# A change to a kernel

A Trainium2 kernel in raw Bass. Each change is traced through the code before it is run; then its result is given, and at the end why.

## The inputs

From the reference program:

~~~python
D_MODEL = 1024
BATCH = 1
SEQ = 512
DEPTH = 1
MEM_LEN = 256
RMS_EPS = 1e-6
RW_HEADS = 8
RW_HEAD_DIM = 64
RW_WIDTH = RW_HEADS * RW_HEAD_DIM
DECAY_LORA = 64
AAA_LORA = 64
LNX_EPS = 64e-5
L2_EPS = 1e-12
SW_HEADS = 8
SW_KV_HEADS = 2
SW_GROUP = SW_HEADS // SW_KV_HEADS
SW_HEAD_DIM = 64
SW_WIDTH = SW_HEADS * SW_HEAD_DIM
SW_KV_WIDTH = SW_KV_HEADS * SW_HEAD_DIM
WINDOW = 128
BLOCK = 128
ROPE_THETA = 10000.0
NEG_INF = -1e30
X_HEADS = 4
X_HEAD_DIM = 128
X_WIDTH = X_HEADS * X_HEAD_DIM
N_BRANCHES = 3
IN_SPLITS = (RW_WIDTH, RW_WIDTH, RW_WIDTH, DECAY_LORA, AAA_LORA, RW_WIDTH,
             SW_WIDTH, SW_KV_WIDTH, SW_KV_WIDTH, SW_WIDTH,
             X_WIDTH, X_WIDTH,
             N_BRANCHES * D_MODEL)
IN_WIDTH = sum(IN_SPLITS)
N_MEM = 256
A_HEADS = 8
HEAD_DIM = 64
A_WIDTH = A_HEADS * HEAD_DIM
IDX_HEADS = 4
IDX_DIM = 64
TOPK_MAX = 256
Q_BLOCK = 128
B_GROUPS = 8
B_WIDTH = D_MODEL - A_WIDTH
CONV_B_WIDTH = 31
MIX_WIDTH = A_WIDTH + B_WIDTH
D_FF = 2816
def setup_inputs(seed=0):
    out = dict(first_inputs(seed))
    for name, value in second_inputs(seed + 1).items():
        if name != "x":
            out[name + "_2"] = value
    return out
def setup_inputs(seed=0):
    import zlib
    import numpy as np
    out = dict(_drawn_inputs(seed))
    spreads = {}
    factors = {'mem_norm_g': 8.0,
     'w2': 3.443,
     'a0': 2.819,
     'k_k': 3.345,
     'lnx_g': 2.698,
     'lnx_b': 8.0,
     'q_norm_g': 8.0,
     'k_norm_g': 8.0,
     'sinks': 8.0,
     'xq_norm_g': 8.0,
     'xk_norm_g': 8.0,
     'norm_mix_g_2': 3.431,
     'conv_b_b_2': 3.574,
     'ln_b_g_2': 5.698,
     'ln_b_b_2': 7.142,
     'norm_cross_g_2': 8.0,
     'norm_mem_g_2': 8.0,
     'norm_ffn_g_2': 3.988,
     'ffn_conv_b_2': 6.032,
     'norm_final_g_2': 2.952}
    for name, (base, spread) in spreads.items():
        noise = np.random.default_rng([zlib.crc32(name.encode()), seed]).standard_normal(out[name].shape)
        drawn = base * np.exp(spread * noise) if base else spread * noise
        out[name] = __import__('jax').numpy.asarray(drawn.astype(out[name].dtype))
    for name, factor in factors.items():
        out[name] = (out[name] * factor).astype(out[name].dtype)
    return out
~~~

## The kernel

This version passes the check below. Parts that the changes do not touch are left out, as marked.

~~~python
import math
from contextlib import ExitStack
import numpy as np
import concourse.bass as bass
from concourse import mybir
P = 128
T = 512
NT = T // P
D = 1024
KD = D // P
M = 256
HD = 64
# ... lines 13 to 20 left out
MASKED = -1e30
TAKEN = -3.3e38
EXP_HALF = math.exp(-0.5)
LN_SHIFT = 30
# ... lines 25 to 49 left out
    row, col = i[:, None], i[None, :]
# ... lines 51 to 85 left out
    after = np.where(col > row, MASKED, 0.0)
# ... lines 87 to 92 left out
        self.sem, self.n = sem, 0
# ... lines 94 to 96 left out
def build(nc, xt, memt, mem2t, weights, cols_d, cst_d, wa2_d, pos_d, pos2_d, out_d):
# ... lines 98 to 102 left out
    ADD, SUB, MUL, MAX, MIN = ALU.add, ALU.subtract, ALU.mult, ALU.max, ALU.min
    with ExitStack() as ctx:
        def sb(name, shape, dt=f32):
            return ctx.enter_context(nc.sbuf_tensor(name, shape, dt))
# ... lines 107 to 114 left out
        trig = sb("trig", [P, 2, T])
# ... lines 116 to 122 stand in the diff
            n = int(np.prod(shape))
            a = arena[:, top[0]:top[0] + n]
            top[0] += n
            assert top[0] <= ARENA, (top, shape)
            names = "abc"[:len(shape)]
            if len(shape) == 1:
                return a
            return a.rearrange(f"p ({' '.join(names)}) -> p {' '.join(names)}",
                               **{m: s for m, s in zip(names[1:], shape[1:])})
        ya, yb, yc = take(4, T), take(4, T), take(4, T)
        r, k, v = take(4, T), take(4, T), take(4, T)
        kk, bb = take(4, T), take(4, T)
        bonus = take(4, T)
        mem = take(KD, M)
        memq = mem.rearrange("p a b -> p (a b)").rearrange("p (a b) -> p a b", a=4)
        arena2 = top[0]
        wa2 = bonus[:, 3, :]
        xq, km, vm = take(4, T), take(4, M), take(2, T)
        skd, sv = take(2, T), take(NT, P)
        SP, PT = take(4, T), take(2, T)
# ... lines 143 to 150 stand in the diff
        bT, kT, vT = take(T), take(T), take(T)
# ... lines 152 to 159 left out
        late = take(2, T)
# ... lines 161 to 188 left out
        bank = [ctx.enter_context(nc.psum_tensor(f"bank{i}", [P, T], f32)) for i in range(2)]
# ... lines 190 to 193 left out
        def col(name, i=0, n=1, of=cols):
            o, m = COLS[name]
            assert i + n <= m
            return of[:, o + i:o + i + n]
        def con(name, i=0, n=P):
            o, m = CST[name]
            return cst[:, o + i * n:o + (i + 1) * n]
# ... lines 201 to 204 left out
        cst_in, cols_in, wa2_in, pos_in, pos2_in, mem_in, mem2_in, out_done = (signal(n) for n in (
            "cst_in", "cols_in", "wa2_in", "pos_in", "pos2_in", "mem_in", "mem2_in", "out_done"))
        dense_done = signal("dense_done")
        dense_act, dense_dve = signal("dense_read_by_act"), signal("dense_read_by_dve")
        v_done, v_read = signal("vbank_done"), signal("vbank_read")
        a_done, a_read = signal("abank_done"), signal("abank_read")
        o_done, o_read = signal("obank_done"), signal("obank_read")
        act_chain, dve_chain, pool_chain = signal("act_chain"), signal("dve_chain"), signal("pool_chain")
        halves, trig_ready = signal("halves"), signal("trig_ready")
        square_ready, total_ready = signal("square_ready"), signal("total_ready")
        sq_ready, rinv_ready, norm_applied = signal("sq_ready"), signal("rinv_ready"), signal("norm_applied")
        raw_ready, raw_used = signal("raw_ready"), signal("raw_used")
        lora_ready, decay_ready, exps_ready, head_done, rk_ready = (signal(n) for n in (
            "lora_ready", "decay_ready", "exps_ready", "head_done", "rk_ready"))
        th_ready, silu_done = signal("th_ready"), signal("silu_done")
        rope_in, rope_done = signal("rope_in"), signal("rope_done")
        bias_ready, exp_done, p_ready, pt_ready = (signal(n) for n in ("bias_ready", "exp_done", "p_ready", "pt_ready"))
# ... lines 222 to 233 left out
        sin_ready, decay_th, u_zero = (signal(n) for n in ("sin_ready", "decay_th", "u_zero"))
# ... lines 235 to 240 left out
        def stage(name, *kinds):
# ... lines 242 to 252 stand in the diff
        stage("index", V8, V8, A8, A8)
# ... lines 254 to 262 left out
        def through(stage_, n):
            done = 0
            while done < len(stage_) and 2 * n >= sum(b for _, b in stage_[:done + 1]):
                done += 1
# ... lines 267 to 281 stand in the diff
        source += range(FRONT + 8 * KD, OUT2_CONV)
# ... lines 283 to 313 left out
        def memory_jobs():
            jobs = []
            for hd in range(4):
                for j in range(2):
                    score = [[(xq[:, hd, tok(2 * j + u_)], km[:, hd, :])] for u_ in range(2)]
                    pv = [(lambda o: o[:, 0:2 * P],
                           [(vm[:, s, tok(hd)], lambda pt, s=s: pt[:, 2 * s * P:2 * (s + 1) * P]) for s in range(2)])]
                    dst = yc[:, hd, tok(j, 2 * P)]
                    jobs.append((M, P ** -0.5, score, None, None, pv, lambda o: o[:, 0:2 * P], dst, dst))
            return jobs
# ... lines 324 to 339 left out
        def cross_jobs():
            jobs = []
            for hd in range(4):
                for j in range(2):
# ... lines 344 to 347 left out
                    jobs.append((M, (2 * P) ** -0.5, score, None, None, pv,
# ... lines 349 to 355 stand in the diff
            return 1, 1, 1
        def sparse_fills(i):
            return (1, 1, 1) if i < 18 else (1, 0, 1)
        def issued(fills, i):
            return sum(sum(fills(k)) for k in range(i + 1))
        block = ctx.enter_context(nc.Block())
        @block.tensor
        def _(pe):
            mm = nc.tensor.matmul
            bufs = {"att": (SP, PT), "sq": kk, "lo": sq}
# ... lines 366 to 372 stand in the diff
                state["block"] += 1
# ... lines 374 to 394 left out
            def dense(src, kt=KD, n=T):
                for _ in dense_pairs([src[:, c, :] for c in range(kt)], n):
                    pass
            def dense_normed():
                o = dense_bank()
                for c in range(KD):
                    state["h"] += 1
                    pe.wait_ge(h_ready.sem, state["h"])
# ... lines 403 to 414 left out
            def stream(list_of_srcs):
                for srcs in list_of_srcs:
                    yield from dense_pairs(srcs)
            def fill(work, pairs=1):
                for _ in range(pairs):
                    next(work, None)
            def finish(work):
                for _ in work:
                    pass
            def dense_tokens_pairs(src, tiles, n=P):
                o = dense_bank()
                w = [weight() for _ in range(KD)]
                for t in range(tiles):
                    for c in range(KD):
                        last = mm(o[:, t * n:(t + 1) * n], src[:, c, tok(t)], w[c][:, 0:n], start=c == 0, stop=c == KD - 1)
                        if t == tiles - 1 and c == KD - 1:
                            end_group(last)
                        if c % 4 == 3:
                            yield
            def dense_tokens(src, tiles, n=P):
                for _ in dense_tokens_pairs(src, tiles, n):
                    pass
# ... lines 437 to 447 left out
            def take_pair(kind):
                _, _, read = rings[kind]
                n = state[kind]
                state[kind] += 2
# ... lines 452 to 464 stand in the diff
                state["total"] += 1
                pe.wait_ge(total_ready.sem, state["total"])
                single("a", con("ones"), slot(0))
            def single(kind, lhsT, rhs, n=T):
# ... lines 469 to 480 stand in the diff
# ... lines 481 to 485 left out
                    if 2 <= i <= n + 1:
# ... lines 487 to 489 left out
                        pe.wait_ge(p_ready.sem, att["p"])
# ... lines 491 to 498 left out
                    if i >= 3:
                        pv = jobs[i - 3][5]
                        att["pt"] += 1
                        pe.wait_ge(pt_ready.sem, att["pt"])
                        o = take_bank("o")
                        pt = bufs["att"][1][:, (att["pt"] - 1) % 2]
                        for view, parts in pv:
                            for s, (vs, ps) in enumerate(parts):
# ... lines 507 to 512 stand in the diff
            norm_sums(con("ones"), 1, KD)
            pe.wait_ge(norm_applied.sem, 1)
            for n in range(4):
                dense(mem, n=M)
# ... lines 517 to 565 stand in the diff
                for hb in range(2):
                    it = 2 * t + hb
                    heads = [(4 * hb + j, (4 * hb + j) // 2, 64 * (j % 2)) for j in range(4)]
                    def gram(o, slot_, lhs, rhs):
                        done = []
# ... lines 571 to 596 left out
# ... lines 597 to 603 stand in the diff
# ... lines 604 to 606 left out
                    for l in range(1, 6):
# ... lines 608 to 614 left out
                        if l == 1:
                            pe.wait_ge(gram_ready.sem, 3 * it + 2)
# ... lines 617 to 621 left out
                        pe.wait_ge(xt_ready.sem, n_ml + it)
# ... lines 623 to 631 left out
                    pe.wait_ge(xt_ready.sem, n_ml + it + 1)
# ... lines 633 to 639 stand in the diff
# ... lines 640 to 658 left out
                    for c in range(2):
# ... lines 660 to 662 left out
                        for j, (hd, i, p0) in enumerate(heads):
                            q0 = (c * 2 + j // 2) * HD
# ... lines 665 to 671 stand in the diff
# ... lines 672 to 696 left out
            bufs["lo"] = sq
# ... lines 698 to 704 stand in the diff
            for j in range(8):
                if j == 0:
                    pe.wait_ge(merged_ready.sem, 8)
# ... lines 708 to 714 stand in the diff
# ... lines 715 to 722 left out
            pe.wait_ge(rope_done.sem, 6 + 3)
# ... lines 724 to 730 left out
            pe.wait_ge(dense_act.sem, reads("act", start["front"] + 7))
# ... lines 732 to 738 left out
            pe.wait_ge(rope_done.sem, 6 + 8)
            pe.wait_ge(norm_applied.sem, NA + 1)
# ... lines 741 to 766 left out
            pe.wait_ge(o_read.sem, state["o"])
# ... lines 768 to 778 left out
            pe.wait_ge(o_read.sem, state["o"])
# ... lines 780 to 788 left out
            pe.wait_ge(total_ready.sem, state["total"] + 1)
# ... lines 790 to 794 left out
        def _(act):
            fn = nc.scalar.activation
            bufs = {"att": (SP, PT), "sq": kk, "lo": sq}
# ... lines 798 to 804 stand in the diff
                sig.inc(ins)
                act.wait_ge(sig.sem, sig.n)
            def dense_in():
                g = mine[st["dense"]]
                act.wait_ge(dense_done.sem, g + 1)
                st["dense"] += 1
                return bank[g % 2]
            def a_in():
# ... lines 813 to 828 stand in the diff
                        do(fn(mean_square(i)[:, 0:n], o[:, 0:n], ACT.Identity, bias=eps, scale=ln_scale))
                    do(fn(slot(i)[:, 0:n], o[:, 0:n], ACT.Ln, bias=eps, scale=ln_scale), a_read)
# ... lines 831 to 836 stand in the diff
                if n >= 2:
                    act.wait_ge(silu_done.sem, n - 1)
                do(fn(dst, o[:, :], ACT.Copy, scale=0.5))
                do(fn(thz[:, n % 2], o[:, :], ACT.Tanh, scale=0.5), th_ready)
                dense_act_inc()
                st["th"] += 1
# ... lines 843 to 845 left out
            def copy_dense(dst, src, **kw):
                do(fn(dst, src, ACT.Copy, **kw), dense_act)
            def raw_tile(n):
                o = dense_in()
                if n >= 2:
                    act.wait_ge(raw_used.sem, n)
                do(fn(raw[:, n % 2, 1:T + 1], o[:, :], ACT.Copy), raw_ready)
                dense_act_inc()
# ... lines 854 to 860 left out
            def read_through(reading, stage_, pairs):
                while reading["done"] < through(stage_, pairs):
                    if stage_[reading["done"]][0] == "act":
                        reading["todo"].pop(0)()
# ... lines 865 to 871 stand in the diff
                        before[i]()
                    read_through(reading, stage_, issued(fills, i - 2))
                    if i < n:
                        nk, scale, score, mask, sinks, *_ = jobs[i]
                        st["p"] += 1
                        act.wait_ge(bias_ready.sem, st["p"])
                        s = (st["p"] - 1) % 4
# ... lines 879 to 886 stand in the diff
                            do(fn(sbuf[:, u_ * nk:(u_ + 1) * nk], raw_scores[:, u_ * nk:(u_ + 1) * nk], ACT.Exp,
# ... lines 888 to 907 left out
            act.dma_start(wa2, wa2_d).then_inc(wa2_in.sem, 16)
# ... lines 909 to 916 left out
            for n in range(4):
# ... lines 918 to 951 stand in the diff
                a_read_inc()
# ... lines 953 to 972 stand in the diff
                        for dst in (bT, aT[:, :, 0:HD], kT, vT):
# ... lines 974 to 977 left out
                    for l in range(1, 6):
# ... lines 979 to 981 left out
                        if l == 1:
# ... lines 983 to 996 stand in the diff
            bufs["lo"] = sq
# ... lines 998 to 1096 left out
        def _(dve):
            V = nc.vector
            bufs = {"att": (SP, PT), "sq": kk, "lo": sq}
# ... lines 1100 to 1107 stand in the diff
                dve.wait_ge(sig.sem, sig.n)
            def signal_now(sig):
                dve.sem_inc(sig.sem, 1)
                sig.n += 1
# ... lines 1112 to 1115 left out
            def ts1(out, a, s1, o0, sig=dve_chain):
                do(V.tensor_scalar(out, a, s1, None, o0), sig)
            def stt(out, a, s, b, o0, o1, sig=dve_chain):
                do(V.scalar_tensor_tensor(out=out, in0=a, scalar=s, in1=b, op0=o0, op1=o1), sig)
            def copy(out, a, sig=dve_chain):
                do(V.tensor_copy(out, a), sig)
            def v_in():
                st["v"] += 1
                dve.wait_ge(v_done.sem, st["v"])
                return bank[2 + (st["v"] - 1) % 2]
            def dense_in():
                g = mine[st["dense"]]
                dve.wait_ge(dense_done.sem, g + 1)
                st["dense"] += 1
                return bank[g % 2]
# ... lines 1131 to 1140 left out
            def read_through(reading, stage_, pairs):
                while reading["done"] < through(stage_, pairs):
                    f = reading["todo"].pop(0)
                    if f is not None:
                        f()
                    reading["done"] += 1
            def gated_todo(tiles):
                return [f for j in tiles for f in (None, lambda j=j: gated(j, False), None, lambda j=j: gated(j, True))]
            def add_square(i, last=KD - 1):
                st["square"] += 1
                dve.wait_ge(square_ready.sem, st["square"])
                if i:
                    tt(slot(0), slot(0), slot(i), ADD, total_ready if i == last else dve_chain)
            def rinv_in(i, n=T):
                st["rinv"] += 1
                dve.wait_ge(rinv_ready.sem, st["rinv"])
                return slot(i)[:, 0:n]
            def rinv_refined(i, n=T):
                y = rinv_in(i, n)
                t = tmp[:, 0, 0:n]
                tt(t, y, y, MUL)
                tt(t, t, mean_square(i)[:, 0:n], MUL)
                ts(t, t, -0.5, 1.5, MUL, ADD)
                tt(t, t, y, MUL)
                return t
            def angles(src, name, sig, which):
                dve.wait_ge(src.sem, 16)
                copy(tmp[:, 1], tmp[:, 0].bitcast(i32))
                if which:
                    dve.wait_ge(rope_done.sem, 6)
# ... lines 1171 to 1186 left out
            def scaled_start(dst0, dst1):
                ri = rinv_in(0)
                tt(dst0, dense_in()[:, :], ri, MUL, dense_dve)
                for i in range(KD - 1):
                    st["used"] += 1
                    dve.wait_ge(h_used.sem, st["used"])
                    tt(h[:, i, :], h[:, i, :], ri, MUL, h_ready)
                o = dense_in()
# ... lines 1195 to 1200 stand in the diff
                tt(tmp[:, 1], o[:, :], trig[:, 0], MUL, v_read)
                tt(dst, tmp[:, 0], tmp[:, 1], ADD, rope_done)
            def rope_dup(dst):
                o = v_in()
                tt(tmp[:, 0], o[:, :], trig[:, 1], MUL, v_read)
# ... lines 1206 to 1211 stand in the diff
                for i in range(n + 4):
# ... lines 1213 to 1227 left out
                                do(V.tensor_tensor_reduce(bufs["att"][0][:, s, part], o[:, part], mask, 1.0, TAKEN, ADD, MAX,
                                                          mx[:, u_:u_ + 1]), v_read if u_ == U - 1 else dve_chain)
# ... lines 1230 to 1234 left out
                    if 1 <= i <= n:
                        nk, scale, score, mask, sinks, *_ = jobs[i - 1]
                        U = len(score)
# ... lines 1238 to 1245 stand in the diff
                        do(V.reciprocal(small[:, s, 8:8 + U], den))
# ... lines 1247 to 1268 left out
            for i in range(4):
# ... lines 1270 to 1310 stand in the diff
                dve.wait_ge(cst_in.sem, 16)
# ... lines 1312 to 1319 left out
                ts(tmp[:, 0], E[5], -1.0, col("k_a", i), ADD, MUL)
# ... lines 1321 to 1337 stand in the diff
            def f4(a):
# ... lines 1339 to 1341 left out
            def v_pair():
                st["v"] += 2
                dve.wait_ge(v_done.sem, st["v"])
# ... lines 1345 to 1356 left out
            masked = tmp[:, 0, 0:4 * C].rearrange("p (j t) -> p j t", j=4)
# ... lines 1358 to 1364 stand in the diff
                    tt(g4(AB), chunk_product(o, 0), chunk4("strictC"), MUL, gram_ready)
                    if it:
                        dve.wait_ge(wu_ready.sem, it)
# ... lines 1368 to 1376 left out
                    for l in range(1, 6):
# ... lines 1378 to 1384 left out
                        if l == 1:
                            o = o_pair()
# ... lines 1387 to 1393 stand in the diff
# ... lines 1394 to 1400 left out
# ... lines 1401 to 1407 stand in the diff
# ... lines 1408 to 1415 left out
# ... lines 1416 to 1422 stand in the diff
# ... lines 1423 to 1425 left out
            for i in range(4):
                ri = rinv_in(i)
# ... lines 1428 to 1431 left out
            for j in range(8):
                dve.wait_ge(dense_act.sem, reads("act", start["gates a"] + j))
# ... lines 1434 to 1550 left out
        def _(pool):
            G = nc.gpsimd
# ... lines 1553 to 1559 stand in the diff
# ... lines 1560 to 1642 left out
    stream = np.concatenate([p.reshape(-1, P, P) for p in parts])
# ... lines 1644 to 1685 left out
~~~

## The check

Each version is built for the chip and then run in the instruction-level simulator with its race detector on. The run must end, and the outputs must be finite and agree with the reference within bounds. A version can fail by a data race, a semaphore race, a deadlock, NaN or inf, wrong values, a read of memory that it has not written, or a refusal by the build. The simulator fills memory that was never written with NaN and refuses most reads of bytes that still belong to an earlier tile.

## Change 1, to the kernel above

~~~diff
--- before.py
+++ after.py
@@ -116,7 +116,7 @@
         sq = sb("sq", [P, 4, T])
         tmp = sb("tmp", [P, 4, T])
         small = sb("small", [P, 4, 16])
-        ARENA = 31300
+        ARENA = 31812
         arena = sb("arena", [P, ARENA])
         top = [0]
         def take(*shape):
@@ -143,8 +143,9 @@
         raw = take(2, 514)
         skn = skd[:, 1, :]
         thz = take(2, T)
-        lwa = thz[:, 0]
-        E = [SP[:, 0], SP[:, 1], SP[:, 2], SP[:, 3], PT[:, 0], PT[:, 1]]
+        lwa = take(T)
+        km2 = km.rearrange("p a b -> p (a b)").rearrange("p (a b) -> p a b", a=2)
+        E = [xq[:, 0], xq[:, 1], xq[:, 2], xq[:, 3], km2[:, 0], km2[:, 1]]
         gexp = sb("gexp", [P, 4, 8])
         end_attn = top[0]
         top[0] = arena2
@@ -242,11 +243,10 @@
             start[name] = len(groups)
             groups.extend(kinds)
         A8, V8, V4 = ("act", KD), ("dve", KD), ("dve", 4)
-        EARLY, LATE = (4, 5), (0, 1, 2, 3, 6, 7)
-        stage("attention operands", *[A8] * (8 + 10 + 8))
-        stage("recurrence operands", *[A8] * 17)
-        stage("gates early", *[A8, V4, A8, V4] * len(EARLY))
-        stage("gates late", *[A8, V4, A8, V4] * len(LATE))
+        GATES = (4, 5, 0, 1, 2, 3, 6, 7)
+        stage("front operands", *[A8] * (8 + 4 + 4 + 4 + 2 + 1))
+        stage("attention fill", *[A8] * (4 + 4 + 8 + 4))
+        stage("gates", *[A8, V4, A8, V4] * len(GATES))
         stage("gates a", *[A8] * 8)
         stage("proj a", *[V4] * 8)
         stage("w_out", *[V8] * 8)
@@ -267,15 +267,19 @@
             return done
         def stage_groups(name, after):
             return groups[start[name]:start[after]]
-        RECUR = stage_groups("recurrence operands", "gates early")
-        GEARLY = stage_groups("gates early", "gates late")
+        FILL1 = stage_groups("attention fill", "gates")
         CROSSKV = [(who, n or KD) for who, n in stage_groups("cross kv", "w_out_2")]
-        GLATE = stage_groups("gates late", "gates a")
+        GATED = stage_groups("gates", "gates a")
         nblocks = sum(n for _, n in groups)
         assert nblocks == weights.shape[0] * PB, (nblocks, weights.shape)
         NPANEL = nblocks // PB
         GLU, FRONT, OUT2_CONV, OUT2 = 696, 760, 952, 984
-        source = [*range(GLU)]
+        QKV, XQ, YB, YC, YA, LWA, K_, R_, V_ = (KD * g for g in (8, 14, 18, 22, 26, 30, 31, 35, 39))
+        source = [*range(QKV), *range(XQ, YB), *range(YC, YA), *range(QKV, XQ), *range(LWA, K_),
+                  *range(YB, YC), *range(K_, R_)]
+        for i in range(4):
+            source += [*range(R_ + KD * i, R_ + KD * (i + 1)), *range(V_ + KD * i, V_ + KD * (i + 1))]
+        source += [*range(YA, LWA), *range(V_ + 4 * KD, GLU)]
         for first in (FRONT + 5 * KD, FRONT + 6 * KD, FRONT + 4 * KD, FRONT + 7 * KD, *range(GLU, GLU + 4 * KD, KD),
                       *range(FRONT, FRONT + 4 * KD, KD), *range(GLU + 4 * KD, GLU + 8 * KD, KD)):
             source += range(first, first + KD)
@@ -349,7 +353,12 @@
                                  lambda o: o[:, :].rearrange("p (c t) -> p c t", c=2),
                                  oc[:, 2 * hd:2 * hd + 2, tok(j, 2 * P)], None))
             return jobs
-        v_before = []
+        v_of_jobs = []
+        KK_AT = 13
+        DECAY_AT = (13, 16, 19, 22)
+        MIXED = [(lwa, 12)] + [(k[:, i, :], 4 + i) for i in range(4)] + [
+            (dst[:, i, :], m + i) for i in range(4) for dst, m in ((r, 0), (v, 8))]
+        GATE_PAIRS = 12
         SPLIT = 14
         POOL_TAPS = TAPS - 1 + SPLIT - 1
         def even_fills(i):
@@ -366,7 +375,7 @@
             def slot(i):
                 return bufs["lo"][:, i, :] if i < 4 else bufs["sq"][:, i - 4, :]
             def mean_square(i):
-                return bufs["att"][0][:, i, :]
+                return bb[:, i, :] if i < 4 else kk[:, 1, :]
             state = {"block": 0, "group": 0, "v": 0, "a": 0, "o": 0, "sq": 0, "total": 0, "h": 0}
             def weight():
                 b = state["block"]
@@ -452,13 +461,13 @@
                 if n:
                     pe.wait_ge(read.sem, n)
                 return vpair if kind == "v" else opair
-            def norm_sums(ones, norms, tiles, n=T):
+            def norm_sums(ones, norms, tiles, n=T, first=0):
                 for i in range(norms):
                     o = take_bank("a")
                     for c in range(tiles):
                         state["sq"] += 1
                         pe.wait_ge(sq_ready.sem, state["sq"])
-                        s = slot(i * tiles + c)
+                        s = slot(first + i * tiles + c)
                         last = mm(o[:, 0:n], ones, s[:, 0:n], start=c == 0, stop=c == tiles - 1)
                     a_done.inc(last)
             def norm_total():
@@ -469,12 +478,14 @@
                 o = take_bank(kind)
                 rings[kind][1].inc(mm(o[:, 0:n], lhsT, rhs, start=True, stop=True))
             att = {"p": 0, "pt": 0}
-            def attention(jobs, work=iter(()), fills=even_fills):
+            def attention(jobs, work=iter(()), fills=even_fills, inject={}):
                 n = len(jobs)
-                v_before.append(state["v"])
+                v_of = []
+                v_of_jobs.append(v_of)
                 for i in range(n + 3):
                     if i < n:
                         nk, _, score, *_ = jobs[i]
+                        v_of.append(state["v"])
                         o = take_bank("v")
                         for u_, parts in enumerate(score):
                             if u_ and parts[0][0].base_partition() != score[0][0][0].base_partition():
@@ -507,6 +518,8 @@
                                 last = mm(view(o), vs, ps(pt), start=s == 0, stop=s == len(parts) - 1)
                         o_done.inc(last)
                     fill(work, fills(i)[2])
+                    if i in inject:
+                        inject[i]()
             pe.wait_ge(ones_in.sem, 16)
             hs = [h[:, c, :] for c in range(KD)]
             norm_sums(con("ones"), 1, KD, M)
@@ -517,49 +530,59 @@
             for n in range(4):
                 dense_tokens(mem, 2)
             dense_normed()
-            for n in range(4):
+            dense(h)
+            norm_sums(con("ones"), 4, 1, M)
+            for n in range(2):
                 dense(h)
-            dense_tokens(h, NT)
-            for n in range(4):
-                dense(h)
+            work = stream([hs] * 11)
+            fill(work, 4)
+            for i in range(2):
+                norm_sums(con("ones"), 2, 1, first=2 * i)
+                fill(work, 2)
+            fill(work, 4 * 9)
             pe.wait_ge(cst_in.sem, 16)
-            work = stream([hs] * 8)
-            norm_sums(con("head_ones"), 4, 1)
-            fill(work, 8)
-            norm_sums(con("head_ones"), 1, 1)
-            fill(work, 4)
-            for i in range(4):
+            for i in range(5):
+                if i < 4:
+                    fill(work)
+                norm_sums(con("head_ones"), 1, 1, first=i)
+            finish(work)
+            work = stream([hs] * 20)
+            pe.wait_ge(norm_applied.sem, 2 + 4 + 4)
+            def rotate_query(i):
                 pe.wait_ge(rope_in.sem, i + 1)
                 single("v", con("rot"), memq[:, i, :])
-            fill(work, 4)
-            pe.wait_ge(rope_in.sem, 5)
-            for s in range(2):
+            def rotate_key(s):
+                pe.wait_ge(rope_in.sem, 5)
                 single("v", con(f"dup{s}"), skn)
                 single("v", con(f"rotdup{s}"), skn)
-            fill(work, 4)
-            norm_sums(con("ones"), 4, 1)
-            fill(work, 8)
-            norm_sums(con("ones"), 4, 1, M)
-            finish(work)
-            work = stream([hs] * 17)
-            pe.wait_ge(rope_done.sem, 6)
-            pe.wait_ge(norm_applied.sem, 2 + 5 + 8)
-            attention(window_jobs() + memory_jobs(), work)
-            finish(work)
-            norm_sums(con("head_ones"), 4, 1)
-            pe.wait_ge(wa2_in.sem, 16)
-            pe.wait_ge(lora_ready.sem, 1)
-            pe.wait_ge(o_read.sem, state["o"])
-            ybs, ycs = ([y[:, c, :] for c in range(4)] for y in (yb, yc))
-            work = stream([hs, ybs, hs, ycs] * len(EARLY))
-            for i in range(4):
+            def decay_sums(i):
+                pe.wait_ge(lora_ready.sem, 1)
                 single("a", wa2[0:64, tok(i)], lwa[0:64, :])
                 single("a", wa2[64:128, tok(i)], lwa[64:128, :])
-                fill(work, 6)
+            def bonus_sum(i):
                 pe.wait_ge(rk_ready.sem, i + 1)
                 single("v", con("head_ones"), E[0])
+            inject = {}
+            for i in range(4):
+                inject[1 + i] = lambda i=i: rotate_query(i)
+                inject[DECAY_AT[i]] = lambda i=i: decay_sums(i)
+                inject[DECAY_AT[i] + 2] = lambda i=i: bonus_sum(i)
+            for s in range(2):
+                inject[5 + s] = lambda s=s: rotate_key(s)
+            def rotated():
+                pe.wait_ge(rope_done.sem, 6)
+            def first_decay():
+                norm_sums(con("head_ones"), 4, 1)
+                decay_sums(0)
+            inject[7] = rotated
+            assert KK_AT == DECAY_AT[0]
+            inject[KK_AT] = first_decay
+            pe.wait_ge(wa2_in.sem, 16)
+            attention(memory_jobs() + window_jobs(), work, inject=inject)
             finish(work)
-            work = stream([hs, ybs, hs, ycs] * len(LATE))
+            ybs, ycs = ([y[:, c, :] for c in range(4)] for y in (yb, yc))
+            work = stream([hs, ybs, hs, ycs] * len(GATES))
+            gates_from = state["o"]
             n_ml = n_xx = 0
             pe.wait_ge(head_done.sem, 4)
             for t in range(NT):
@@ -597,7 +620,9 @@
                     chunk_gram(o, 0, k, kk)
                     for last in gram(o, 1, bb, r):
                         o_done.inc(last)
-                    fill(work)
+                    if it == 0:
+                        pe.wait_ge(o_read.sem, gates_from)
+                    fill(work, 2)
                     if hb == 0:
                         for src in (bb, kk, k, v):
                             o = take_bank("a")
@@ -633,7 +658,7 @@
                     pe.wait_ge(av_ready.sem, it + 1)
                     o = take_bank("a")
                     a_done.inc(chunk_products(o, XT, aT[:, 4 * hb:4 * hb + 4, :], P))
-                    fill(work)
+                    fill(work, 2)
                     pe.wait_ge(wu_ready.sem, it + 1)
                     pe.wait_ge(gram_ready.sem, 3 * it + 3)
                     o = take_bank("v")
@@ -665,7 +690,7 @@
                             mm(o[p0:p0 + 64, q0:q0 + HD], bT[cr, tok(hd, HD)], WU[cr, j, HD:P], start=True, stop=False)
                             last = mm(o[p0:p0 + 64, q0:q0 + HD], kT[cr, tok(hd, HD)], vT[cr, tok(hd, HD)], start=False, stop=True)
                     v_done.inc(last)
-                    fill(work, 2)
+                    fill(work, 3)
                 pe.wait_ge(mn_ready.sem, 2 * (t + 1))
                 for c in range(2):
                     cc = 2 * t + c
@@ -698,7 +723,7 @@
             finish(work)
             for j in range(8):
                 if j == 0:
-                    pe.wait_ge(norm_applied.sem, 2 + 5 + 8 + 4 + 4)
+                    pe.wait_ge(norm_applied.sem, 2 + 8 + 5 + 4 + 4)
                 for _ in dense_pairs([ya[:, c, :] for c in range(4)]):
                     pass
             bufs.update(att=(SP2, PT2), sq=sq_hi2)
@@ -708,7 +733,7 @@
                 if j == 2:
                     norm_sums(con("ones"), 1, KD, M)
                 dense(merged)
-            NA = 2 + 5 + 8 + 4 + 4
+            NA = 2 + 8 + 5 + 4 + 4
             dense_scaled()
             dense_tokens(h, NT, 68)
             work = stream([hs] * 12)
@@ -798,7 +823,7 @@
             def slot(i):
                 return bufs["lo"][:, i, :] if i < 4 else bufs["sq"][:, i - 4, :]
             def mean_square(i):
-                return bufs["att"][0][:, i, :]
+                return bb[:, i, :] if i < 4 else kk[:, 1, :]
             st = {"dense": 0, "a": 0, "norm": 0, "th": 0, "p": 0, "pt": 0, "gate": 0, "tap": 0, "product": 0}
             mine = [g for g, (w, _) in enumerate(groups) if w == "act"]
             def do(ins, sig=act_chain):
@@ -813,16 +838,14 @@
                 st["a"] += 1
                 act.wait_ge(a_done.sem, st["a"])
                 return bank[4 + (st["a"] - 1) % 2]
-            def norms(srcs, tiles, ln_scale, eps, out_bias="zero", n=T, scales=None, refined=False, after=None, preload=False):
+            def norm_squares(srcs, n=T, scales=None, after=None):
                 act.wait_ge(norm_applied.sem, st["norm"])
-                if preload:
-                    nc.scalar.preload_act_table_set("natural_log_exp_and_others")
                 for i, s in enumerate(srcs):
                     if after is not None:
                         act.wait_ge(dense_dve.sem, after + i + 1)
                     do(fn(slot(i)[:, 0:n], s, ACT.Square, scale=1.0 if scales is None else scales[i]),
                        sq_ready if after is None else square_ready)
-                cnt = len(srcs) // tiles
+            def norm_rinv(cnt, ln_scale, eps, out_bias="zero", n=T, refined=False):
                 for i in range(cnt):
                     o = a_in()
                     if refined:
@@ -831,6 +854,12 @@
                 for i in range(cnt):
                     do(fn(slot(i)[:, 0:n], slot(i)[:, 0:n], ACT.Exp, bias=col(out_bias), scale=-0.5), rinv_ready)
                 st["norm"] += cnt
+            def norms(srcs, tiles, ln_scale, eps, out_bias="zero", n=T, scales=None, refined=False, after=None, preload=False):
+                if preload:
+                    act.wait_ge(norm_applied.sem, st["norm"])
+                    nc.scalar.preload_act_table_set("natural_log_exp_and_others")
+                norm_squares(srcs, n, scales, after)
+                norm_rinv(len(srcs) // tiles, ln_scale, eps, out_bias, n, refined)
             def silu_in(dst):
                 o = dense_in()
                 n = st["th"]
@@ -865,7 +894,7 @@
                     reading["done"] += 1
             def attention(jobs, stage_=(), todo=(), fills=even_fills, before={}):
                 n = len(jobs)
-                v0 = v_before.pop(0)
+                v_of = v_of_jobs.pop(0)
                 reading = {"done": 0, "todo": list(todo)}
                 for i in range(n + 2):
                     if i in before:
@@ -879,8 +908,8 @@
                         sbuf = bufs["att"][0][:, s]
                         raw_scores = sbuf
                         if mask is None:
-                            act.wait_ge(v_done.sem, v0 + i + 1)
-                            raw_scores = bank[2 + (v0 + i) % 2]
+                            act.wait_ge(v_done.sem, v_of[i] + 1)
+                            raw_scores = bank[2 + v_of[i] % 2]
                         for u_ in range(len(score)):
                             if sinks is not None:
                                 do(fn(small[:, s, 6 + u_:7 + u_], sinks[:, u_:u_ + 1], ACT.Exp, bias=small[:, s, 2 + u_:3 + u_], scale=1.0))
@@ -918,34 +947,34 @@
                 copy_dense(km[:, n, :], dense_in()[:, 0:M])
             for n in range(4):
                 copy_dense(vm[:, :, tok(n)], dense_in()[:, 0:M].rearrange("p (s d) -> p s d", s=2))
+            norm_squares([km[:, i, :] for i in range(4)], M)
+            for n in range(2):
+                copy_dense(xq[:, n], dense_in()[:, :])
+            norm_rinv(4, 1.0 / P, col("eps6"), n=M, refined=True)
+            for n in range(2, 4):
+                copy_dense(xq[:, n], dense_in()[:, :])
+            norm_squares([xq[:, i, :] for i in range(4)])
+            norm_rinv(4, 1.0 / P, col("eps6"), refined=True)
+            for n in range(4):
+                silu_in(yc[:, n])
             for n in range(4):
                 copy_dense(memq[:, n], dense_in()[:, :])
             copy_dense(skn, dense_in()[:, :])
+            norm_squares([memq[:, i, :] for i in range(4)] + [skn])
+            norm_rinv(5, 1.0 / HD, col("eps6"), refined=True)
             copy_dense(sv, dense_in()[:, :].rearrange("p (s d) -> p s d", s=NT))
-            for n in range(4):
-                copy_dense(xq[:, n], dense_in()[:, :])
-            norms([memq[:, i, :] for i in range(4)], 1, 1.0 / HD, col("eps6"), refined=True)
-            for n in range(2):
-                silu_in(yb[:, n])
-            norms([skn], 1, 1.0 / HD, col("eps6"), refined=True)
-            for n in range(2, 4):
-                silu_in(yb[:, n])
-            silu_in(yc[:, 0])
-            norms([xq[:, i, :] for i in range(4)], 1, 1.0 / P, col("eps6"), refined=True)
-            for n in range(1, 3):
-                silu_in(yc[:, n])
-            norms([km[:, i, :] for i in range(4)], 1, 1.0 / P, col("eps6"), n=M, refined=True)
-            silu_in(yc[:, 3])
             act.wait_ge(raw_used.sem, 1)
-            attention(window_jobs() + memory_jobs(), RECUR,
-                      [lambda n=n: silu_in(ya[:, n]) for n in range(4)] + [lambda n=n: raw_tile(n) for n in range(13)])
-            act.wait_ge(raw_used.sem, 1 + 13)
-            norms([k[:, i, :] for i in range(4)], 1, 2.0 ** LN_SHIFT, col("kk_eps"), "kk_bias", scales=[col("k_k", i) for i in range(4)])
-            do(fn(lwa[0:64, :], lwa[0:64, :], ACT.Tanh), lora_ready)
-            act.wait_ge(halves.sem, 1)
-            reading = {"done": 0, "todo": [gate] * (2 * len(EARLY))}
-            for i in range(4):
-                if i:
+            raw_tile(0)
+            def kk_squares():
+                act.wait_ge(raw_used.sem, 1 + 1)
+                do(fn(lwa[0:64, :], lwa[0:64, :], ACT.Tanh), lora_ready)
+                act.wait_ge(raw_used.sem, 1 + 5)
+                norm_squares([k[:, i, :] for i in range(4)], scales=[col("k_k", i) for i in range(4)])
+            def decay_tanh(i):
+                if i == 0:
+                    norm_rinv(4, 2.0 ** LN_SHIFT, col("kk_eps"), "kk_bias")
+                    act.wait_ge(halves.sem, 1)
+                else:
                     act.wait_ge(head_done.sem, i)
                 o = a_in()
                 do(fn(E[0], o[:, :], ACT.Tanh, bias=col("w0", i, of=half), scale=0.5), decay_th)
@@ -953,20 +982,27 @@
                 o = a_in()
                 do(fn(E[5], o[:, :], ACT.Tanh, bias=col("a0", i, of=half), scale=0.5), decay_th)
                 a_read_inc()
+            def decay_exps(i):
                 act.wait_ge(decay_ready.sem, i + 1)
                 do(fn(E[1], E[2], ACT.Exp))
                 do(fn(E[4], E[2], ACT.Exp, scale=-1.0))
                 do(fn(E[3], E[3], ACT.Exp))
                 do(fn(gexp[:, i, 0:7], gexp[:, i, 0:7], ACT.Exp), exps_ready)
-                read_through(reading, GEARLY, 6 * i)
-            read_through(reading, GEARLY, 24)
+            before = {KK_AT: kk_squares}
+            for i in range(4):
+                before[DECAY_AT[i] + 1] = lambda i=i: decay_tanh(i)
+                before[DECAY_AT[i] + 2] = lambda i=i: decay_exps(i)
+            attention(memory_jobs() + window_jobs(), FILL1,
+                      [lambda n=n: silu_in(yb[:, n]) for n in range(4)] + [lambda n=n: raw_tile(n) for n in range(1, 13)] +
+                      [lambda n=n: silu_in(ya[:, n]) for n in range(4)], before=before)
             act.wait_ge(head_done.sem, 4)
-            reading = {"done": 0, "todo": [gate] * (2 * len(LATE))}
+            act.wait_ge(silu_done.sem, 12)
+            reading = {"done": 0, "todo": [gate] * (2 * len(GATES))}
             act.wait_ge(o_read.sem, 24)
             for t in range(NT):
                 for hb in range(2):
                     it = 2 * t + hb
-                    read_through(reading, GLATE, 9 * it)
+                    read_through(reading, GATED, GATE_PAIRS * it)
                     if hb == 0:
                         if t:
                             act.wait_ge(mn_ready.sem, 2 * t)
@@ -983,14 +1019,14 @@
                             o = a_in()
                             do(fn(aT[:, 4 * hb:4 * hb + 4, HD:P], o[:, 0:4 * HD].rearrange("p (h d) -> p h d", h=4), ACT.Copy), av_ready)
                             a_read_inc()
-                        read_through(reading, GLATE, 9 * it + l)
+                        read_through(reading, GATED, GATE_PAIRS * it + 1 + l)
                     o = a_in()
                     if it:
                         act.wait_ge(mn_ready.sem, it)
                     do(fn(WU, o[:, :].rearrange("p (h d) -> p h d", h=4), ACT.Copy), wu_ready)
                     a_read_inc()
-                    read_through(reading, GLATE, 9 * it + 6)
-            read_through(reading, GLATE, 6 * 12)
+                    read_through(reading, GATED, GATE_PAIRS * it + 7)
+            read_through(reading, GATED, 12 * len(GATES))
             act.wait_ge(lnx_ready.sem, 5)
             bufs["lo"] = gn_sq
             norms([rwy[:, i, :] for i in range(4)], 1, 1.0 / HD, col("eps_lnx"))
@@ -1100,8 +1136,8 @@
             def slot(i):
                 return bufs["lo"][:, i, :] if i < 4 else bufs["sq"][:, i - 4, :]
             def mean_square(i):
-                return bufs["att"][0][:, i, :]
-            st = {"dense": 0, "v": 0, "gate": 0, "o": 0, "rinv": 0, "square": 0, "used": 0, "tap": 0, "att": 0, "exp": 0}
+                return bb[:, i, :] if i < 4 else kk[:, 1, :]
+            st = {"dense": 0, "v": 0, "gate": 0, "o": 0, "rinv": 0, "square": 0, "used": 0, "tap": 0, "att": 0, "exp": 0, "freed": 0}
             mine = [g for g, (w, _) in enumerate(groups) if w == "dve"]
             def do(ins, sig=dve_chain):
                 sig.inc(ins)
@@ -1195,6 +1231,9 @@
                 tt(h[:, KD - 1, :], h[:, KD - 1, :], ri, MUL, h_ready)
                 tt(dst1, o[:, :], ri, MUL, dense_dve)
                 signal_now(norm_applied)
+            def rope_between(rope_):
+                free_scores()
+                rope_()
             def rope(dst, src):
                 tt(tmp[:, 0], src, trig[:, 1], MUL)
                 o = v_in()
@@ -1206,6 +1245,10 @@
                 o = v_in()
                 tt(tmp[:, 1], o[:, :], trig[:, 0], MUL, v_read)
                 tt(dst, tmp[:, 0], tmp[:, 1], ADD, rope_done)
+            def free_scores():
+                st["freed"] = st["att"]
+                dve.wait_ge(exp_done.sem, st["att"])
+                signal_now(v_read)
             def attention(jobs, stage_=(), todo=(), fills=even_fills, after={}):
                 n = len(jobs)
                 reading = {"done": 0, "todo": list(todo)}
@@ -1238,8 +1281,9 @@
                         s = st["exp"] % 4
                         st["exp"] += 1
                         dve.wait_ge(exp_done.sem, st["exp"])
-                        if mask is None:
+                        if mask is None and st["freed"] < st["exp"]:
                             signal_now(v_read)
+                            st["freed"] = st["exp"]
                         den = small[:, s, 4:4 + U]
                         if sinks is not None:
                             tt(den, den, small[:, s, 6:6 + U], ADD)
@@ -1270,41 +1314,32 @@
                 dve.wait_ge(x_in[i].sem, 16)
             apply_norm("norm_g")
             for i in range(4):
-                ri = rinv_refined(i)
-                stt(memq[:, i, :], memq[:, i, :], col("q_g"), ri, MUL, MUL, norm_applied)
-                signal_now(rope_in)
-            ri = rinv_refined(0)
-            stt(skn, skn, col("k_g"), ri, MUL, MUL, norm_applied)
-            signal_now(rope_in)
-            dve.wait_ge(sin_ready.sem, 1)
-            for i in range(4):
-                rope(memq[:, i, :], memq[:, i, :])
-            for s in range(2):
-                rope_dup(skd[:, s, :])
+                ri = rinv_refined(i, M)
+                stt(km[:, i, :], km[:, i, :], col("xk_g"), ri, MUL, MUL, norm_applied)
             for i in range(4):
                 ri = rinv_refined(i)
                 stt(xq[:, i, :], xq[:, i, :], col("xq_g"), ri, MUL, MUL, norm_applied)
-            for i in range(4):
-                ri = rinv_refined(i, M)
-                stt(km[:, i, :], km[:, i, :], col("xk_g"), ri, MUL, MUL, norm_applied)
-            dve.wait_ge(silu_done.sem, 8)
+            for i in range(5):
+                ri = rinv_refined(i)
+                dst = memq[:, i, :] if i < 4 else skn
+                stt(dst, dst, col("q_g" if i < 4 else "k_g"), ri, MUL, MUL, norm_applied)
+                signal_now(rope_in)
+            dve.wait_ge(sin_ready.sem, 1)
+            mixed = []
             def shifted(n):
                 dve.wait_ge(raw_ready.sem, n + 1)
                 cur, prev = raw[:, n % 2, 1:T + 1], raw[:, n % 2, 0:T]
-                m, dst = (12, lwa) if n == 0 else [(4, k), (0, r), (8, v)][(n - 1) // 4]
-                if n:
-                    m, dst = m + (n - 1) % 4, dst[:, (n - 1) % 4, :]
-                else:
-                    dve.wait_ge(silu_done.sem, 12)
+                dst, m = MIXED[n]
                 tt(tmp[:, 2], prev, cur, SUB)
                 stt(dst, tmp[:, 2], col("mu", m), cur, MUL, ADD, raw_used)
-            attention(window_jobs() + memory_jobs(), RECUR, [None] * 4 + [lambda n=n: shifted(n) for n in range(13)])
-            for i in range(4):
-                ri = rinv_in(i)
-                ts1(tmp[:, 0], ri, 1e12, MIN)
-                stt(kk[:, i, :], k[:, i, :], col("k_k", i), tmp[:, 0], MUL, MUL, norm_applied)
-            reading = {"done": 0, "todo": gated_todo(EARLY)}
-            for i in range(4):
+                mixed.append(m)
+            def kk_apply():
+                for i in range(4):
+                    ri = rinv_in(i)
+                    ts1(tmp[:, 0], ri, 1e12, MIN)
+                    stt(kk[:, i, :], k[:, i, :], col("k_k", i), tmp[:, 0], MUL, MUL, norm_applied)
+            def decay_sums(i):
+                assert {4 + i, i} <= set(mixed)
                 dve.wait_ge(decay_th.sem, 2 * i + 1)
                 half_decay = -0.5 * EXP_HALF
                 ts(E[0], E[0], half_decay, half_decay, MUL, ADD)
@@ -1321,17 +1356,33 @@
                 stt(k[:, i, :], tmp[:, 0], 1.0, k[:, i, :], ADD, MUL)
                 stt(E[0], r[:, i, :], col("r_k", i), k[:, i, :], MUL, MUL, rk_ready)
                 tt(bb[:, i, :], kk[:, i, :], E[5], MUL)
+            def decay_apply(i):
+                assert 8 + i in mixed
                 dve.wait_ge(exps_ready.sem, i + 1)
                 stt(kk[:, i, :], kk[:, i, :], -1.0, E[3], MUL, MUL)
                 tt(bb[:, i, :], bb[:, i, :], E[4], MUL)
                 tt(k[:, i, :], k[:, i, :], E[4], MUL)
                 tt(r[:, i, :], r[:, i, :], E[1], MUL)
-                read_through(reading, GEARLY, 6 * i)
                 o = v_in()
                 tt(bonus[:, i, :], o[:, :], v[:, i, :], MUL, v_read)
                 signal_now(head_done)
-            read_through(reading, GEARLY, 24)
-            reading = {"done": 0, "todo": gated_todo(LATE)}
+            def first_decay():
+                kk_apply()
+                decay_sums(0)
+            after = {}
+            for i in range(4):
+                after[1 + i] = lambda i=i: rope_between(lambda: rope(memq[:, i, :], memq[:, i, :]))
+                after[DECAY_AT[i] + 1] = lambda i=i: decay_sums(i)
+                after[DECAY_AT[i] + 2] = lambda i=i: decay_apply(i)
+            for s in range(2):
+                after[5 + s] = lambda s=s: rope_between(lambda: rope_dup(skd[:, s, :]))
+            after[KK_AT + 1] = first_decay
+            after[10] = lambda: dve.wait_ge(silu_done.sem, 8)
+            shifted(0)
+            dve.wait_ge(silu_done.sem, 4)
+            attention(memory_jobs() + window_jobs(), FILL1, [None] * 4 + [lambda n=n: shifted(n) for n in range(1, 13)] + [None] * 4,
+                      after=after)
+            reading = {"done": 0, "todo": gated_todo(GATES)}
             b22 = [P, 2, 2, P]
             def mask4(a):
                 return a.unsqueeze(1).unsqueeze(1).broadcast_to(b22)
@@ -1358,7 +1409,7 @@
             for t in range(NT):
                 for hb in range(2):
                     it = 2 * t + hb
-                    read_through(reading, GLATE, 9 * it)
+                    read_through(reading, GATED, GATE_PAIRS * it)
                     o = v_pair()
                     if it:
                         dve.wait_ge(ml_ready.sem, 5 * it)
@@ -1387,7 +1438,7 @@
                             tt(f4(RK), product(o, 0), incl, MUL, gram_ready)
                             signal_now(o_read)
                             signal_now(o_read)
-                        read_through(reading, GLATE, 9 * it + l + 1)
+                        read_through(reading, GATED, GATE_PAIRS * it + 2 + l)
                     rs = r[:, 2 * hb:2 * hb + 2, tok(t)]
                     o = v_in()
                     tt(rs, rs, o[:, 0:2 * P].rearrange("p (i t) -> p i t", i=2), ADD, v_read)
@@ -1401,7 +1452,7 @@
                     o = v_in()
                     copy(NN[:, :, 2 * hb * HD:2 * (hb + 1) * HD], o[:, 0:4 * HD].rearrange("p (c d) -> p c d", c=2), v_read)
                     signal_now(mn_ready)
-                    read_through(reading, GLATE, 9 * it + 7)
+                    read_through(reading, GATED, GATE_PAIRS * it + 9)
                 for c in range(2):
                     cc = 2 * t + c
                     src = NN[:, c]
@@ -1416,7 +1467,7 @@
                     if cc < 7:
                         tt(St[:, (cc + 1) % 2].rearrange("p (i d) -> p i d", i=4), src.rearrange("p (i d) -> p i d", i=4),
                            gexp[:, :, cc:cc + 1].broadcast_to([P, 4, HD]), MUL, state_ready)
-            read_through(reading, GLATE, 6 * 12)
+            read_through(reading, GATED, 12 * len(GATES))
             signal_now(lnx_ready)
             for i in range(4):
                 o = v_in()
@@ -1553,7 +1604,7 @@
             def do(ins, sig=pool_chain):
                 sig.inc(ins)
                 pool.wait_ge(sig.sem, sig.n)
-            dst = [y[:, n] for y in (yb, yc, ya) for n in range(4)]
+            dst = [y[:, n] for y in (yc, yb, ya) for n in range(4)]
             for n in range(12):
                 pool.wait_ge(th_ready.sem, n + 1)
                 do(G.tensor_scalar(thz[:, n % 2], thz[:, n % 2], 1.0, None, ADD))
~~~

### Trace

1. Inventory, in diff order.
   - `ARENA` grows by 512 elements.
   - `lwa` leaves `thz` and gets its own `take(T)`. `E` moves from `SP`/`PT` to `xq` and `km2` (a view of `km`).
   - Stages become "front operands" (23 groups), "attention fill" (20) and "gates". The weight `source` order follows.
   - `mean_square` moves to `bb[:, i]` and `kk[:, 1]` on PE, ACT and DVE. `norm_sums` gains `first`.
   - `v_before` becomes `v_of_jobs`, one v-ring number per job. PE gains `inject`, ACT `before` hooks and DVE `after` hooks.
   - The PE front is rewritten: `dense(h)`, norm sums, `stream([hs] * 11)`, then attention with rotations and decay injected.
   - ACT `norms` splits into `norm_squares` and `norm_rinv`; its front order becomes km, vm, xq, yc, memq, skn, sv, raw 0.
   - DVE reorders its norms and adds `free_scores`, `rope_between`, `kk_apply`, `decay_sums` and `decay_apply`.
   - Gate reads use `GATE_PAIRS = 12`. The Pool `dst` order becomes yc, yb, ya.

2. Space. `lwa` adds 512 fp32, or 2 KiB per partition, and `ARENA` rises by 512. The other SBUF tensors are largely left out, so no total can be formed.

3. Does the front's group order agree between PE and ACT?
   - PE: `dense(mem, n=M)` four times (km), `dense_tokens(mem, 2)` four times (vm), `dense_normed()`, `dense(h)`, then two more `dense(h)`. That is 12 groups; 11 from the stream make 23.
   - ACT: km 4, vm 4, xq 4, yc 4, memq 4, skn, sv, `raw_tile(0)`. That is also 23.
   - `source`: `range(QKV)` is 8 groups, `XQ..YB` 4, `YC..YA` 4, `QKV..XQ` 6 and `LWA..K_` 1, again 23 in ACT's order. Counts and banks agree, so no wait is short here.

4. Does each group have the orientation its reader expects?
   - The removed PE text was `dense_normed()`, four `dense(h)`, `dense_tokens(h, NT)`, four `dense(h)`. The old reader order was memq 4, skn, sv, xq 4, so `dense_tokens(h, NT)` produced sv.
   - `dense_tokens_pairs` issues `mm(o[:, t * n:(t + 1) * n], src[:, c, tok(t)], w[c][:, 0:n], ...)`. The tensor-engine page of the Trainium skill gives a matmul as `lhsT.T @ rhs`; with h stationary, output partitions are tokens and columns are features.
   - In the new text sv is the tenth item of `stream([hs] * 11)`. `stream` runs `yield from dense_pairs(srcs)`, the routine that `dense` also uses for memq and skn, with features on partitions and 512 tokens along columns.
   - All eleven items are the same `hs`, so nothing passed marks the tenth as token-major.

5. Could the reader compensate? `copy_dense(sv, dense_in()[:, :].rearrange("p (s d) -> p s d", s=NT))` is unchanged. It now stores `sv[p, s, d]` = feature p of token 128s + d, where it formerly stored token 128s + p, feature d.
   - The shape `[128, 4, 128]` fits both readings, so the build has no shape to refuse.
   - No other write of `sv` is added. The rebuilt call remains `window_jobs()`, whose body is left out and outside the diff. Every 128x128 tile of the window branch's values is therefore transposed.
   - The body of `dense_pairs` is also left out, but its use for skn and memq in the old code fixes its orientation. Each group still consumes 8 blocks in both forms, so timing and weights stay in step.

6. Stream counts. Fills are 4 + 2*2 + 36 = 44 pairs, all 11 groups at 4 pairs each. The later `if i < 4: fill(work)` gets nothing, harmlessly, through `next(work, None)`.
   - The `a` ring: the four km sums follow xq1, and ACT reads xq0 and xq1 before `norm_rinv`. The third sum can obtain its `a_read`.

7. The v ring with rotations. PE: score0 is #1, score1 #2, rotate0 #3, score2 #4.
   - DVE at i=1 releases #1 after exp 0. `free_scores` waits for exp count 2 and releases #2, and `rope` then releases #3. `st["freed"] = 2` suppresses a second release for job 1 at i=2. The i=5 and i=6 hooks each consume two numbers. Score7 is #16.

8. Can masked job 8 release job 7's bank early? DVE at i=8 signals `v_read` from job 8's max before waiting for exp 7, so the count reaches 16 and score9 (#18, the same bank as #16) may pass its own wait.
   - Another line must order ACT's exp 7. PE issues three pairs per iteration; pair 25, the first of i=8, starts fill group 6, which reuses group 4's bank.
   - ACT reads group 4 (20 pairs) under `issued(fills, i - 2)` first at i=8 (21 pairs), after exp 7 on its in-order queue. The wait for that bank therefore precedes score9, and the hazard closes.

9. `E` over `xq` and `km`. Memory scores 0 to 7 finish before ACT's first `E` write at i=14, since exp 7 and later scores precede it. The new alias meets no live operand.
   - `bonus[:, 3]` overlays `wa2`. It is written only in `decay_apply(3)`, after `decay_th` from the last `wa2` product.

10. Decay deadlines. `kk_squares` at ACT i=13 needs `raw_used >= 6`, which is `shifted(4)`, the 8th fill group. ACT has read 33 pairs, or 8 groups, by i=12.
   - DVE's `shifted` lag sits in a left-out line; a lag of i-3 gives 33 pairs at i=13 and 36 for `decay_sums(0)` at i=14, satisfying both. This line alone cannot be settled.
   - At `before[14]` ACT reads four norm sums and then two decay products, the order in which PE `first_decay` issues them. `decay_apply(0)` takes #v after score 15, matching `inject[15]`.

11. `silu` outputs. Pool's yc, yb, ya matches ACT's calls. DVE waits for 4 before memory jobs, for 8 at `after[10]`, and ACT waits for 12 before gates.
   - `mean_square` in `bb`/`kk` is consumed before k-normalisation in the front. Later aliases are partly left out.

12. Weighing. The certain fault is sv: computed feature-major and copied as token-major on every schedule, finite and fully written. The riskiest ordering, score9 against exp 7, closes through the dense bank wait. The hidden DVE lag is only a possibility. The run is expected to end with finite outputs whose window-attention branch is wrong.

Verdict before the run: it gives wrong values (chance of passing: 5 in 100).

### Result

The version deadlocked.

~~~text
DeadlockException: Deadlock detected!
simulate(): machine quiescent with 10 timeline(s) still parked — deadlock:
  Core 0: ACT waits for PE, PE waits for ACT.
  Core 0: ACT is stuck at I-6291 (Activation, kernel.py:980): abank_done (Sem121) is 46 and must be >= 47. PE I-925 (Matmult, kernel.py:479) would add 1, but comes 4 instructions after I-920, where PE is stuck; 129 more instructions would add to it.
  Core 0: PE is stuck at I-920 (EventSemaphore, just before kernel.py:399): dense_read_by_act (Sem117) is 38 and must be >= 39. ACT I-6302 (EventSemaphore, just before kernel.py:915) would add 1, but comes 6 instructions after I-6291, where ACT is stuck; 107 more instructions would add to it.
  Core 0: DVE is stuck at I-8715 (TensorTensor, kernel.py:1149): raw_ready (Sem135) is 12 and must be >= 13. ACT I-6300 (Activation, kernel.py:881) would add 1, but comes 5 instructions after I-6291, where ACT is stuck.
  Core 0: SP is stuck at I-11761 (DMACopy, kernel.py:1653): dense_done (Sem116) is 40 and must be >= 41. PE I-949 (Matmult, kernel.py:399) would add 1, but comes 23 instructions after I-920, where PE is stuck; 168 more instructions would add to it.
  Core 0: P
~~~

## Trying a fix

ACT line 980 is `decay_tanh(3)` at `before[23]`: `abank_done` is 46, and `decay_sums(3)` of PE's `inject[22]` supplies 47. PE stops earlier, in the last fill of i=22. That is pair 69, which starts fill group 17 (group 40) and needs group 38, finished at pair 64, read: `dense_read_by_act` must be 39. ACT at i=22 had read only `issued(fills, 20)`, 63 pairs, so 38 groups; the next read follows `before[23]`. DVE and SP wait downstream, and the message is cut. `DECAY_AT` sets this off; 13, 16 and 19 hold. One repair is to let ACT read 64 pairs before that hook. Moving 22 to 23 does so in all three queues and collides with no hook. Separately, steps 4 and 5 hold: the stream must issue `sv` token-major.

~~~diff
--- before.py
+++ after.py
@@ -356,5 +356,5 @@
         v_of_jobs = []
         KK_AT = 13
-        DECAY_AT = (13, 16, 19, 22)
+        DECAY_AT = (13, 16, 19, 23)
         MIXED = [(lwa, 12)] + [(k[:, i, :], 4 + i) for i in range(4)] + [
             (dst[:, i, :], m + i) for i in range(4) for dst, m in ((r, 0), (v, 8))]
@@ -535,5 +535,9 @@
             for n in range(2):
                 dense(h)
-            work = stream([hs] * 11)
+            def front_work():
+                yield from stream([hs] * 9)
+                yield from dense_tokens_pairs(h, NT)
+                yield from stream([hs])
+            work = front_work()
             fill(work, 4)
             for i in range(2):
~~~

At i=23 PE needs nothing past group 38, which ACT reads there from 66 pairs. With 24 jobs, hooks 24 and 25 lie inside the ACT and DVE loops, and 25 inside PE's. `sv` now yields 8 times, so 44 fills end after it and the four single fills carry raw 0; blocks and groups keep their counts. The new gate schedule has not yet run, and hidden lines there may still fail, which weighs most. Chance of passing: 70 in 100.

The patched version passed the check.

The run confirms the two edits together: the wait cycle is gone and the outputs agree. Neither hunk was tested alone, so the `sv` fault never showed by itself; the patched version was not run on a chip. The patch cures both faults and adds no wait. Letting ACT read 64 pairs before the hook is one repair and not the only one: issuing `inject[22]` before the last fill of i=22 would also break this cycle (not run). It gives up one iteration of the fourth projection's lead over the loop's end. `read_through` still follows `before[i]()` in ACT's `attention`, so a later change of pacing can meet the same cycle.

## Why change 1 failed

The rule is that of two in-order queues: they must not both place their wait for the other ahead of the step that releases the other. It comes from the code's own waits. Before the change the decay projections followed the attention's `finish(work)`, so no hook stood between ACT and its reads of the attention's fill groups. A chip running these waits would hang too (not run). The second fault's rule is that a matmul's stationary operand sets the output's partitions, so `sv` needs h stationary; `dense_tokens(h, NT)` gave that before.

The trace in hindsight. Step 10 stopped too early. It checked `kk_squares` at 13 and `decay_tanh(0)` at 14, then moved on; iterations 17, 20 and 23 were never traced. It did not ask whether PE reaches `inject[i]`, though `fill(work, fills(i)[2])` precedes it and may need a bank that ACT frees only after `before[i + 1]()`.

The printed numbers separate the cases. Before the hooks of 14, 17 and 20 ACT has read 36, 45 and 54 pairs, and PE needs 36, 44 and 52. Before that of 23 it has read 63 and PE needs 64. Step 8 had already used this dense-bank wait, as protection only. The body of `dense_bank` and the places of the other two fills in PE's loop are left out; the counts 38, 39 and 40 in the messages fit this reading.

Steps 3 to 5 found a separate fault: `sv` computed feature-major by `stream([hs] * 11)`. The patched version does not have it, since it uses `dense_tokens_pairs(h, NT)`. The run of change 1 stopped before showing its effect. Step 12 was wrong to expect that run to end with finite outputs.

To carry over. When a hook with a cross-engine wait is inserted in a paced loop, compare at every hook iteration what the producer needs freed before its hook with what the consumer has freed before its wait; the last hook can miss by one pair where the earlier ones fit.
